# A change to a kernel

A Trainium2 kernel in Tile. Each change is traced through the code before it is run; then its result is given, and at the end why.

## The inputs

From the reference program:

~~~python
D_MODEL = 1024
BATCH = 1
SEQ = 512
DEPTH = 2
N_MIXERS = 2
N_A = (DEPTH + 1) // 2
N_B = DEPTH // 2
D_RNN = D_MODEL
LRU_BLOCKS = 16
LRU_BW = D_RNN // LRU_BLOCKS
LRU_CONV = 4
LRU_C = 8.0
RWKV_N = 64
RWKV_H = D_MODEL // RWKV_N
R_DECAY = 64
R_AAA = 64
R_GATE = 160
GN_EPS = 64e-5
D_FF = 3 * D_MODEL
FFN_CONV = 3
RMS_EPS = 1e-6
kernel_name = 'hybrid_rglru_rwkv7_convffn'
_drawn_inputs = setup_inputs
def setup_inputs(seed: int = 0) -> dict:
    key = jax.random.key(seed)
    ks = iter(jax.random.split(key, 48))
    f32 = jnp.float32
    nrm = lambda shape, scale: jax.random.normal(next(ks), shape, f32) * scale
    uni = lambda shape, lo, hi: jax.random.uniform(next(ks), shape, f32, lo, hi)
    d = D_MODEL
    u_a = uni((N_A, D_RNN), 0.9, 0.999)
    a_init = u_a ** (1.0 / LRU_C)
    return {
        'x': nrm((BATCH, SEQ, d), 1.0),
        'lru_norm': 1.0 + nrm((N_A, d), 0.02),
        'lru_w_in': nrm((N_A, d, 2 * D_RNN), d ** -0.5),
        'lru_b_in': nrm((N_A, 2 * D_RNN), 0.01),
        'lru_conv_w': nrm((N_A, LRU_CONV, D_RNN), LRU_CONV ** -0.5),
        'lru_conv_b': nrm((N_A, D_RNN), 0.01),
        'lru_gate_w': nrm((N_A, 2, LRU_BLOCKS, LRU_BW, LRU_BW), LRU_BW ** -0.5),
        'lru_gate_b': nrm((N_A, 2, LRU_BLOCKS, LRU_BW), 0.01),
        'lru_lambda': jnp.log(a_init) - jnp.log1p(-a_init),
        'lru_w_out': nrm((N_A, D_RNN, d), D_RNN ** -0.5),
        'lru_b_out': nrm((N_A, d), 0.01),
        'rwkv_norm': 1.0 + nrm((N_B, d), 0.02),
        'rwkv_mix': uni((N_B, 6, d), 0.0, 1.0),
        'rwkv_w_rkv': nrm((N_B, 3, d, d), d ** -0.5),
        'rwkv_w0': uni((N_B, d), -5.0, -1.0),
        'rwkv_w1': nrm((N_B, d, R_DECAY), d ** -0.5),
        'rwkv_w2': nrm((N_B, R_DECAY, d), 0.1 * R_DECAY ** -0.5),
        'rwkv_a0': nrm((N_B, d), 0.1),
        'rwkv_a1': nrm((N_B, d, R_AAA), d ** -0.5),
        'rwkv_a2': nrm((N_B, R_AAA, d), 0.1 * R_AAA ** -0.5),
        'rwkv_g1': nrm((N_B, d, R_GATE), d ** -0.5),
        'rwkv_g2': nrm((N_B, R_GATE, d), R_GATE ** -0.5),
        'rwkv_k_k': 0.85 + nrm((N_B, d), 0.05),
        'rwkv_k_a': 1.0 + nrm((N_B, d), 0.05),
        'rwkv_r_k': nrm((N_B, RWKV_H, RWKV_N), 0.1),
        'rwkv_ln_w': 1.0 + nrm((N_B, d), 0.02),
        'rwkv_ln_b': nrm((N_B, d), 0.01),
        'rwkv_w_out': nrm((N_B, d, d), d ** -0.5),
        'ffn_norm': 1.0 + nrm((DEPTH, d), 0.02),
        'ffn_w_up': nrm((DEPTH, d, 2 * D_FF), d ** -0.5),
        'ffn_conv_w': nrm((DEPTH, FFN_CONV, D_FF), FFN_CONV ** -0.5),
        'ffn_conv_b': nrm((DEPTH, D_FF), 0.01),
        'ffn_w_down': nrm((DEPTH, D_FF, d), D_FF ** -0.5),
        'final_norm': 1.0 + nrm((d,), 0.02),
    }
def setup_inputs(seed=0):
    import zlib
    import numpy as np
    out = dict(_drawn_inputs(seed))
    spreads = {}
    factors = {'lru_norm': 3.71,
     'lru_gate_b': 8.0,
     'lru_b_out': 16.467,
     'rwkv_norm': 3.418,
     'rwkv_w1': 8.0,
     'rwkv_w2': 8.0,
     'rwkv_a0': 2.97,
     'rwkv_a1': 3.14,
     'rwkv_a2': 3.123,
     'rwkv_k_k': 3.48,
     'rwkv_ln_w': 50.344,
     'rwkv_ln_b': 64.0,
     'ffn_conv_b': 28.751,
     'final_norm': 8.036,
     'ffn_norm': 8.0}
    for name, (base, spread) in spreads.items():
        noise = np.random.default_rng([zlib.crc32(name.encode()), seed]).standard_normal(out[name].shape)
        drawn = base * np.exp(spread * noise) if base else spread * noise
        out[name] = __import__('jax').numpy.asarray(drawn.astype(out[name].dtype))
    for name, factor in factors.items():
        out[name] = (out[name] * factor).astype(out[name].dtype)
    return out
~~~

## The kernel

This version passes the check below. Parts that the changes do not touch are left out, as marked.

~~~python
from contextlib import ExitStack
import concourse.bass as bass
import concourse.tile as tile
from concourse import mybir
from concourse.masks import make_identity
F32 = mybir.dt.float32
F32R = mybir.dt.float32r
AF = mybir.ActivationFunctionType
ALU = mybir.AluOpType
AX = mybir.AxisListType
PSUM = bass.MemoryType.PSUM
DRAM = bass.MemoryType.DRAM
P = 128
D = 1024
T = 512
KB = D // P
DFF = 3072
FB = DFF // P
C = 64
NC = T // C
EPS = 1e-6
GN_EPS = 64e-5
DECAY_C = 0.6065306597126334
N4 = 21
PARAMS = [
# ... lines 26 to 33 left out
class Kernel:
    def __init__(self, ctx, tc, I, out, upto=None):
        self.ctx, self.tc, self.nc, self.I, self.out, self.upto = ctx, tc, tc.nc, I, out, upto
    def mm3(self, ps, w, x, start, stop):
        nc = self.nc
        wh, wl = w
        xh, xl = x
        nc.tensor.matmul(ps, wh, xh, start=start, stop=False)
        nc.tensor.matmul(ps, wh, xl, start=False, stop=False)
        nc.tensor.matmul(ps, wl, xh, start=False, stop=stop)
    def push(self, task, lane=0):
        self.tasks[lane].append(task)
    def background(self, n, lane=0):
        tasks = self.tasks[lane]
        self.due[lane] += n
        while self.due[lane] >= 1:
            self.due[lane] -= 1
            while tasks and next(tasks[0], None) is None:
                tasks.pop(0)
    def drain(self):
        for lane, tasks in enumerate(self.tasks):
            while tasks:
                self.background(1, lane)
    def bank(self, name="ps"):
        return self.psum.tile([P, 512], F32, tag="bank", name=name, bufs=8)
    def b4(self, dt, shape, name):
        return self.xsp.tile([P] + list(shape), dt, tag="b4", name=name, bufs=N4)
    def pair(self, name):
        t = self.b4(F32R, (2, T), name)
        return t[:, 0], t[:, 1]
    def split(self, src, hi, lo, dve=False):
        (self.nc.vector.tensor_copy if dve else self.nc.scalar.copy)(hi, src)
        self.nc.vector.tensor_tensor(lo, src, hi.bitcast(F32), ALU.subtract)
    def plan_weights(self):
        I = self.I
        plan = []
        def add(w, r0, c0, k=2):
            plan.append((w[r0 : r0 + k * P, c0 : c0 + D // k].rearrange("(k p) c -> p k c", p=P), k))
        def full(w, groups, rows=8):
            for g in groups:
                for k in range(0, rows, 2):
                    add(w, k * P, g * 512)
        def ffn(l):
            up, dn = I["ffn_w_up"][l], I["ffn_w_down"][l]
            def gu(third):
                for sub in range(2):
                    for half in range(2):
                        for k in range(0, 8, 2):
                            add(up, k * P, half * DFF + third * 1024 + sub * 512)
            def dd(third):
                for g in range(2):
                    for k in range(0, 8, 2):
                        add(dn, third * 1024 + k * P, g * 512)
# ... lines 87 to 107 left out
    def weights_load(self, upto):
        while self.n_load < min(upto, len(self.plan)):
            i = self.n_load
            src, k = self.plan[i]
            raw = self.b4(F32, (k, D // k), f"raw{i}")
            self.nc.sync.dma_start(raw, src)
            self.loaded[i] = raw
            self.n_load += 1
    def weights_split(self, upto):
        while self.n_split < min(upto, len(self.plan)):
            i = self.n_split
            self.weights_load(i + 1)
            raw = self.loaded.pop(i)
            k = self.plan[i][1]
            hi = self.b4(F32R, (k, D // k), f"wh{i}")
            lo = self.b4(F32R, (k, D // k), f"wl{i}")
            self.split(raw, hi, lo)
            self.splitted[i] = (hi, lo)
            self.n_split += 1
    def next_weights(self):
        i = self.n_used
        self.weights_load(i + 3)
        self.weights_split(i + 2)
        self.n_used += 1
        return self.splitted.pop(i)
    def project_gen(self, xs, evac, nob=4, kb=8, kc=2, join=2):
        pss = [self.bank(f"acc{o}") for o in range(nob)]
        n = kb // kc
        for cs in [[c] for c in range(n - join)] + [list(range(max(n - join, 0), n))]:
            ws = [self.next_weights() for _ in cs]
            for o in range(nob):
                for c, (wh, wl) in zip(cs, ws):
                    for k in range(kc):
# ... lines 141 to 143 left out
                        if k % 2:
# ... lines 145 to 148 left out
                            yield c + 1 if last else c if half else 0
    def project(self, *args, after=None, rate=2, rate1=0, **kw):
        for c in self.project_gen(*args, **kw):
            self.background(rate)
            self.background(rate1, 1)
            if c and after:
                after(c - 1)
    def setup(self):
        self.tasks, self.due = ([], []), [0, 0]
        nc, tc, ctx = self.nc, self.tc, self.ctx
        self.const = ctx.enter_context(tc.tile_pool(name="const", bufs=1))
        self.psum = ctx.enter_context(tc.tile_pool(name="psum", bufs=1, space=PSUM))
        self.xsp = ctx.enter_context(tc.tile_pool(name="xsp", bufs=1))
        dram = ctx.enter_context(tc.tile_pool(name="dram", bufs=1, space=DRAM))
        self.xd = dram.tile([P, KB, T], F32, name="xd")
        self.tgd = dram.tile([160, T], F32, name="tgd")
        c = self.const
        self.x = c.tile([P, KB, T], F32, name="x")
        self.ident = c.tile([P, P], F32, name="ident")
        make_identity(nc, self.ident)
        self.inv_d = c.tile([P, 1], F32, name="inv_d")
        nc.vector.memset(self.inv_d, 1.0 / D)
        half = lambda i: slice(i * 64, i * 64 + 64)
        self.masks = ms = [c.tile([P, 2, C], F32, name=f"mask{q}") for q in range(2)]
        for q in range(2):
# ... lines 174 to 178 left out
        self.mhalf = c.tile([P, 1], F32, name="mhalf")
        nc.vector.memset(self.mhalf, -0.5)
        self.pv = c.tile([P, 4 * P], F32, name="pv")
# ... lines 182 to 187 left out
    def load_params(self):
        nc, I = self.nc, self.I
        raw = self.xsp.tile([P, 4, P], F32, tag="sq", name="pvraw", bufs=3)
# ... lines 191 to 203 left out
    def params_group(self, g):
        ps = self.bank("pvps")
        self.nc.tensor.transpose(ps[:, :P], self.pvraw[:, g, :], self.ident)
        self.nc.vector.tensor_copy(self.pv[:, g * P : (g + 1) * P], ps[:, :P])
    def params_rest(self):
        nc = self.nc
        for g in range(1, 4):
            self.params_group(g)
            yield 1
        self.om = self.const.tile([P, 48], F32, name="om")
        self.oka = self.const.tile([P, 8], F32, name="oka")
        self.nkk = self.const.tile([P, 8], F32, name="nkk")
        nc.vector.tensor_scalar(self.om, self.vec("rwkv_mix", 0, 48), -1.0, 1.0, ALU.mult, ALU.add)
        nc.vector.tensor_scalar(self.oka, self.vec("rwkv_k_a", 0, 8), -1.0, 1.0, ALU.mult, ALU.add)
        nc.vector.tensor_scalar(self.nkk, self.vec("rwkv_k_k", 0, 8), -1.0, None, ALU.mult)
        yield 1
    def vec(self, name, i, n=1):
        c = self.col[name] + i
        return self.pv[:, c : c + n]
    def norm_begin(self):
        self.sqacc = self.xsp.tile([P, T], F32, tag="sq", name="sqacc", bufs=3)
    def norm_block(self, cb, gain, room=None):
# ... lines 226 to 232 left out
        else:
            sq = self.xsp.tile([P, T], F32, tag="sq", name="sq", bufs=3)
# ... lines 235 to 237 left out
    def norm_end(self):
        nc = self.nc
        ps = self.bank("ssq")
        for b in range(4):
            nc.tensor.matmul(ps[:, b : b + 1], self.sqacc[:, b * P : (b + 1) * P], self.inv_d, start=True, stop=True)
        ms = self.xsp.tile([P, 4], F32, tag="ms", name="ms", bufs=2)
        nc.vector.tensor_scalar(ms, ps[:, :4], EPS, None, ALU.add)
        return self.inverse_root(ms)
    def inverse_root(self, ms):
        nc = self.nc
        rs = self.xsp.tile([P, 4], F32, tag="rs", name="rs", bufs=2)
        nc.gpsimd.tensor_tensor(rs, ms, self.mhalf.to_broadcast([P, 4]), ALU.pow)
        pb = self.bank("rbc")
        for b in range(4):
            nc.tensor.matmul(pb[:, b * P : (b + 1) * P], rs[:, b : b + 1].to_broadcast([P, P]), self.ident, start=True, stop=True)
        rb = self.xsp.tile([P, T], F32, tag="sq", name="rb", bufs=3)
        nc.scalar.copy(rb, pb)
        return rb
    def load_x(self):
# ... lines 257 to 259 left out
        ln = self.const.tile([P, 8], F32, name="ln")
        lnr = self.const.tile([8, P], F32, name="lnr")
# ... lines 262 to 267 left out
        ps = self.bank("lnps")
        nc.tensor.transpose(ps[:, :8], lnr, self.ident[0:8, 0:8])
        nc.vector.tensor_copy(ln, ps[:, :8])
        self.ssq = self.const.tile([P, 4, 4], F32, name="ssq4")
        xs = []
        def block(cb):
            ps = self.bank("xT")
            for b in range(4):
                nc.tensor.transpose(ps[:, b * P : (b + 1) * P], xin[cb // 2][:, b, cb % 2 * P : cb % 2 * P + P], self.ident)
            hi, lo = self.pair(f"xs{cb}")
            nc.scalar.mul(hi, ps, ln[:, cb : cb + 1])
            nc.vector.scalar_tensor_tensor(lo, ps, ln[:, cb : cb + 1], hi.bitcast(F32), ALU.mult, ALU.subtract)
            xs.append((hi, lo))
            nc.vector.tensor_copy(self.x[:, cb, :], ps)
        def squares(i):
            for b in range(4):
                sq = self.xsp.tile([P, 256], F32, tag="sq", name="sqin", bufs=3)
                self.tc.keep_in_program_order(nc.scalar.activation(sq, xin[i][:, b, :], AF.Square, accum_out=self.ssq[:, b, i : i + 1]))
        return xs, block, squares
    def lru(self):
        nc, tc, I = self.nc, self.tc, self.I
        xs, block, squares = self.load_x()
        with tc.tile_pool(name="lru", bufs=1) as pool:
            def t(tag, bufs, dt=F32, n=T):
                return pool.tile([P, n], dt, tag=tag, name=tag, bufs=bufs)
# ... lines 293 to 297 left out
            gh = pool.tile([P, 2, 8, P], F32R, name="gh")
            gl = pool.tile([P, 2, 8, P], F32R, name="gl")
            nsp, sp, hsp, cb2, nb = (pool.tile([P, 8], F32, name=n) for n in ("nsp8", "sp8", "hsp8", "cb2", "nb"))
            graws = []
            def gate_weights():
                lam = self.vec("lru_lambda", 0, 8)
                y, s, s2 = (pool.tile([P, 8], F32, name=n) for n in ("spy", "sps", "sps2"))
# ... lines 305 to 342 left out
            def first(c):
# ... lines 344 to 351 left out
                elif c == 2:
                    ms = self.xsp.tile([P, 4], F32, tag="ms", name="ms", bufs=2)
# ... lines 354 to 356 left out
            def take(b, ps):
                u = us[b] = t("u", 4, n=T + 3)
                nc.vector.tensor_copy(u[:, 0:3], nb[:, b : b + 1].to_broadcast([P, 3]))
                nc.vector.tensor_tensor(u[:, 3:], ps, rbs[0], ALU.mult)
            def gates(b):
                u = us.pop(b)
                xr = t("xr", 3)
                cw = lambda j: self.vec("lru_conv_w", j * 8 + b)
                nc.vector.tensor_scalar(xr, u[:, 0:T], cw(0), cb2[:, b : b + 1], ALU.mult, ALU.add)
                for j in range(1, 4):
# ... lines 367 to 384 left out
            def recur(bs):
                for b in bs:
                    nc.scalar.activation(st[b][2], st[b][2], AF.Sqrt)
                    nc.vector.tensor_tensor(st[b][1], st[b][1], st[b][2], ALU.mult)
                    yield 1
                for b in bs:
                    r, i, th = st[b]
                    nc.scalar.activation(r, r, AF.Exp, scale=nsp[:, b : b + 1])
                    nc.vector.scalar_tensor_tensor(i, r, 1.0, i, ALU.add, ALU.mult)
                    nc.vector.tensor_tensor_scan(i, r, i, 0.0, ALU.mult, ALU.add)
                    yield 1
            outs = {}
            yn = {}
            def branch(b, ps):
                yn[b] = t("yn", 4)
                nc.vector.tensor_tensor(yn[b], ps, rbs[0], ALU.mult)
            def gated(bs):
# ... lines 402 to 404 left out
                for b in bs:
# ... lines 406 to 409 left out
                    else:
                        ox = pool.tile([P, 2, T], F32R, tag="out", name="out", bufs=4)
# ... lines 412 to 415 left out
            for g in range(2):
                self.project(xs, lambda o, ps: take(g * 4 + o, ps), after=None if g else first, rate=1.5 if g else 1, join=2 if g else 1)
                for b in range(4):
                    self.push(gates(g * 4 + b))
                self.push(recur(range(g * 4, g * 4 + 4)))
            for g in range(2):
                self.project(xs, lambda o, ps: branch(g * 4 + o, ps), rate=1.6)
                self.push(gated(range(g * 4, g * 4 + 4)))
            xs2 = {}
            self.norm_begin()
            def fin(b, ps):
                xb = self.x[:, b, :]
                nc.vector.scalar_tensor_tensor(xb, ps, self.vec("lru_b_out", b), xb, ALU.add, ALU.add)
                xs2[b] = self.norm_block(b, self.vec("ffn_norm", b))
            for g in range(2):
                self.project(outs, lambda o, ps: fin(g * 4 + o, ps))
        return xs2
    def ffn(self, l, xs, finish, after=None):
        nc, tc = self.nc, self.tc
        last = l == 1
        with tc.tile_pool(name=f"ffn{l}", bufs=1) as pool:
            def t(tag, bufs, dt=F32, n=T):
                return pool.tile([P, n], dt, tag=tag, name=tag, bufs=bufs)
            rbs = []
            gpads = [pool.tile([P, T + 2], F32, name=f"gpad{i}") for i in range(2)]
# ... lines 441 to 443 left out
            if last:
                xtok = pool.tile([P, 4, D], F32, name="xtok")
            def by_tokens():
                for b in range(4):
                    for h in range(2):
                        ps = self.bank("xtk")
                        for j in range(4):
                            nc.tensor.transpose(ps[:, j * P : (j + 1) * P], self.x[:, h * 4 + j, b * P : (b + 1) * P], self.ident)
                        nc.scalar.copy(xtok[:, b, h * 512 : (h + 1) * 512], ps)
                        yield 1
            def start(c):
                if c == 1:
                    rbs.append(self.norm_end())
                    if last:
                        self.push(by_tokens())
            def gate_up(third):
                hid = []
                for sub in range(2):
                    ges = {}
                    def gate(o, ps):
                        fb = third * 8 + sub * 4 + o
                        gp = gpads[fb % 2]
                        nc.vector.tensor_tensor(gp[:, 2:], ps, rbs[0], ALU.mult)
                        cv = t("cv", 2)
                        cw = lambda j: self.vec(f"ffn_conv_w{l}", j * FB + fb)
                        nc.scalar.activation(cv, gp[:, 0:T], AF.Identity, bias=self.vec(f"ffn_conv_b{l}", fb), scale=cw(0))
                        for j in range(1, 3):
                            nc.vector.scalar_tensor_tensor(cv, gp[:, j : j + T], cw(j), cv, ALU.mult, ALU.add)
                        ges[o] = t("ge", 5)
                        nc.scalar.activation(ges[o], cv, AF.Gelu_apprx_tanh)
                    def up(o, ps):
                        un = t("un", 2)
                        nc.vector.tensor_tensor(un, ps, rbs[0], ALU.mult)
                        nc.vector.tensor_tensor(un, un, ges[o], ALU.mult)
                        if third == 1 and o % 2:
                            hh, hl = self.pair("hid")
                        else:
                            hx = pool.tile([P, 2, T], F32R, tag="hid", name="hid", bufs=12)
                            hh, hl = hx[:, 0], hx[:, 1]
                        self.split(un, hh, hl)
                        hid.append((hh, hl))
                    self.project(xs, gate, after=None if rbs else start, rate=0.5)
                    self.project(xs, up, rate=0.5)
                return hid
            def down(third, hid):
                final = third == 2
                for g in range(2):
# ... lines 491 to 511 left out
                    else:
                        def ev(o, ps):
                            b = g * 4 + o
                            xb = self.x[:, b, :]
                            nc.vector.tensor_tensor(xb, xb, ps, ALU.add)
                            if final:
                                finish(b, t)
                        self.project(hid, ev)
            h0 = gate_up(0)
            h1 = gate_up(1)
# ... lines 522 to 528 left out
            if not last:
                after()
    def lora_weights(self):
        nc, I = self.nc, self.I
        self.lora = {}
        def rows(name):
            return I[name][0].rearrange("(k p) c -> p k c", p=P)
        def scaled(t, raw, vec, i, n):
            v = vec[:, i * 8 : i * 8 + 8].unsqueeze(2).to_broadcast([P, KB, n])
            nc.vector.tensor_tensor(t, raw, v, ALU.mult)
# ... lines 539 to 570 left out
    def rwkv(self):
        nc, tc = self.nc, self.tc
        x = self.x
        with tc.tile_pool(name="rbig", bufs=1) as big:
            PC = big.tile([P, KB, NC], F32, name="PC")
            selk = big.tile([P, KB, 8], F32, name="selk")
            early = [big.tile([P, 2, 2, T], F32R, tag=f"LT{i}", name=f"early{i}", bufs=1) for i in range(2)]
            again = lambda name, *shape, dt=F32: big.tile([P] + list(shape), dt, tag=name, name=name, bufs=1)
            self.LT = lambda i: again(f"LT{i}", 32, C)
            with tc.tile_pool(name="rl", bufs=1) as pool:
                AR, BK = ([again(f"{part}{i}", 4, 4, 4 * C) for i in range(2)] for part in ("AR", "BK"))
                mk, mr = self.rwkv_lora_k(pool, AR, BK, early)
            LTs = {}
            with tc.tile_pool(name="rk", bufs=1) as pool:
                mv = self.rwkv_krv(pool, mk, mr, AR, BK, PC, selk, LTs)
            with tc.tile_pool(name="rch", bufs=1) as pool:
                return self.rwkv_chunks(pool, mv, AR, BK, PC, selk, LTs, again)
    def mix(self, i, cb, at=None, late=False, dve=False):
        nc, h = self.nc, self.x
        mt = self.xsp.tile([P, T], F32, tag="sq", name="mt", bufs=3)
# ... lines 591 to 597 left out
        nc.vector.scalar_tensor_tensor(mt[:, 1:], h[:, cb, : T - 1], self.vec("rwkv_mix", i * 8 + cb), mt[:, 1:], ALU.mult, ALU.add)
        hi, lo = at or self.pair("mix")
        self.split(mt, hi, lo, dve)
        return hi, lo
    def mixes(self, i, out):
        for cb in range(len(out), KB):
            out.append(self.mix(i, cb, late=True, dve=i == 0))
            yield 1
    @staticmethod
    def inner(t, b):
        return t[b // 4][:, b % 4, :, C : 3 * C].rearrange("p c (q t) -> p c q t", t=C)
    @staticmethod
    def outer(t, b):
        return t[b // 4][:, b % 4].rearrange("p c (q t) -> p c q t", t=C)[:, :, 0::3, :]
    @staticmethod
    def bytok(t):
        return t.rearrange("p (c q t) -> p c q t", q=2, t=C)
    def rwkv_lora(self, xs):
        nc = self.nc
        self.drain()
        L = self.lora
        w = lambda key, cb: (L[key][0][:, cb, :], L[key][1][:, cb, :])
        ps = {}
        self.mk, rbs = [], []
        def first(*keys):
            for key in keys:
                ps[key] = self.bank("l" + key)
            for cb in range(KB):
                for key in keys:
                    self.mm3(ps[key][0:64] if key == "g2" else ps[key], w(key, cb), xs[cb], cb == 0, cb == KB - 1)
                if cb == 3 and not rbs:
                    rbs.append(self.norm_end())
        def mixes(n):
            for cb in range(len(self.mk), n):
                nc.vector.scalar_tensor_tensor(self.x[:, cb, :], self.x[:, cb, :], self.vec("rwkv_norm", cb), rbs[0], ALU.mult, ALU.mult)
                self.mk.append(self.mix(1, cb))
        first("wa0", "wa1")
        mixes(4)
        first("g0", "g1")
        mixes(7)
        first("g2")
        rb = rbs[0]
        self.first = ps, rb
    def rwkv_lora_k(self, pool, AR, BK, early):
        nc, I = self.nc, self.I
        (ps, rb), mk = self.first, self.mk
        def shifted(cur, old, name):
            f = pool.tile([P, T], F32, tag="lf", name=name, bufs=2)
            g = pool.tile([P, T + 1], F32, tag="lo", name=name, bufs=1)
            nc.vector.memset(g[:, 0:1], 0.0)
            nc.vector.tensor_tensor(g[:, 1:], old, rb, ALU.mult)
            nc.vector.tensor_tensor(f, cur, rb, ALU.mult)
            nc.vector.tensor_tensor(f, f, g[:, 0:T], ALU.add)
            return f
        tw, ta = pool.tile([P, T], F32R, name="tw"), pool.tile([P, T], F32R, name="ta")
        f = shifted(ps["wa0"], ps["wa1"], "lwa")
        nc.scalar.activation(f[0:64, :], f[0:64, :], AF.Tanh)
        nc.scalar.copy(ta[64:128, :], f[64:128, :])
        nc.vector.tensor_tensor(ta[0:64, :], f[64:128, :], ta[64:128, :].bitcast(F32), ALU.subtract)
        nc.scalar.copy(tw[0:64, :], f[0:64, :])
        nc.vector.tensor_tensor(tw[64:128, :], f[0:64, :], tw[0:64, :].bitcast(F32), ALU.subtract)
        nc.vector.scalar_tensor_tensor(self.x[:, 7, :], self.x[:, 7, :], self.vec("rwkv_norm", 7), rb, ALU.mult, ALU.mult)
        mk.append(self.mix(1, 7))
        def gate():
            f1 = shifted(ps["g0"], ps["g1"], "lg")
            nc.scalar.activation(f1, f1, AF.Sigmoid)
            nc.sync.dma_start(self.tgd[0:P, :], f1)
            yield 1
            f2 = pool.tile([P, T], F32, tag="lf", name="lf2", bufs=2)[0:64]
            f3 = pool.tile([P, T + 1], F32, tag="lo", name="lf3", bufs=1)[0:32]
            nc.vector.tensor_tensor(f2, ps["g2"][0:64, :], rb[0:64], ALU.mult)
            nc.vector.memset(f3[:, 0:1], 0.0)
            nc.scalar.copy(f3[:, 1:], f2[32:64, :])
            nc.vector.tensor_tensor(f2[0:32], f2[0:32], f3[:, 0:T], ALU.add)
            nc.scalar.activation(f2[0:32], f2[0:32], AF.Sigmoid)
            nc.sync.dma_start(self.tgd[P:160, :], f2[0:32])
            yield 1
        def second():
            keep = pool.tile([P, 2, C], F32, name="keep")
            nc.vector.memset(keep, 1.0)
            nc.vector.memset(keep[:, :, 0:1], 0.0)
            kp = keep.rearrange("p q t -> p (q t)")
            ws = []
            for name, r in (("w2", 0), ("a2", 64)):
                raw = self.b4(F32, (D,), "l2raw")
                nc.sync.dma_start(raw[0:64, :], I["rwkv_" + name][0])
                nc.sync.dma_start(raw[64:128, :], I["rwkv_" + name][0])
                hi, lo = self.b4(F32R, (D,), "l2h"), self.b4(F32R, (D,), "l2l")
                nc.scalar.copy(hi, raw)
                nc.vector.tensor_tensor(lo[r : r + 64, :], raw[r : r + 64, :], hi[r : r + 64, :].bitcast(F32), ALU.subtract)
                ws.append((hi, lo))
                yield 1
            for _ in range(4):
                yield 1
            for b in range(KB):
                s = slice(b * P, (b + 1) * P)
                ps = self.bank("l2w")
                nc.tensor.matmul(ps, ws[0][0][:, s], tw, start=True, stop=False)
                nc.tensor.matmul(ps, ws[0][1][0:64, s], tw[0:64, :], start=False, stop=True)
                sg = pool.tile([P, T], F32, tag="sg", name="sg", bufs=2)
                nc.scalar.activation(sg, ps, AF.Sigmoid, bias=self.vec("rwkv_w0", b))
                yield 1
                for c in range(4):
                    nc.vector.tensor_tensor_scan(AR[b // 4][:, b % 4, c, C : 3 * C], kp, sg[:, c * P : (c + 1) * P], 0.0, ALU.mult, ALU.add)
                ps = self.bank("l2a")
                nc.tensor.matmul(ps, ws[1][0][:, s], ta, start=True, stop=False)
                nc.tensor.matmul(ps, ws[1][1][64:128, s], ta[64:128, :], start=False, stop=True)
                nc.scalar.activation(self.inner(BK, b), self.bytok(ps), AF.Sigmoid, bias=self.vec("rwkv_a0", b))
                yield 1
        self.push(second())
        mr = []
        def rest():
            for cb in range(4):
                v = early[cb // 2]
                mr.append(self.mix(0, cb, (v[:, cb % 2, 0], v[:, cb % 2, 1])))
                yield 1
        self.push(rest())
        self.push(gate())
        self.project(mk, lambda o, ps: nc.scalar.copy(self.outer(BK, o), self.bytok(ps)))
        self.drain()
        return mk, mr
    def rwkv_krv(self, pool, mk, mr, AR, BK, PC, selk, LTs):
        nc = self.nc
        def t(tag, bufs):
            return pool.tile([P, T], F32, tag=tag, name=tag, bufs=bufs)
        sel = pool.tile([P, 4, 8], F32, name="sel")
        nkk = pool.tile([P, KB, 8], F32, name="nkk")
        for m in (sel, selk, nkk):
            nc.gpsimd.memset(m, 0.0)
        for e in range(2):
            hb = slice(e * 64, e * 64 + 64)
            for b in range(4):
                nc.gpsimd.memset(sel[hb, b, 2 * b + e : 2 * b + e + 1], 1.0)
            for b in range(KB):
                c = 2 * (b % 4) + e
                nc.gpsimd.tensor_copy(selk[hb, b, c : c + 1], self.vec("rwkv_r_k", b)[hb])
                nc.gpsimd.tensor_copy(nkk[hb, b, c : c + 1], self.nkk[hb, b : b + 1])
        back = self.b4(F32, (KB, P), "back")
        for b in range(KB):
            psb = self.bank("back")
            nc.tensor.transpose(psb[0:8, 0:P], nkk[:, b, :], self.ident)
            nc.scalar.copy(back[0:8, b, :], psb[0:8, 0:P])
        ppads = [pool.tile([P, NC, C + 1], F32, name=f"ppad{i}") for i in range(2)]
        for pp in ppads:
            nc.vector.memset(pp[:, :, 0:1], 1.0)
        bytok = self.bytok
        def prepare(g):
            ssq = self.bank("ssq")
            for b in range(4):
                sq = t("tmp", 2)
                nc.scalar.activation(bytok(sq), self.outer(BK, g * 4 + b), AF.Square, scale=self.vec("rwkv_k_k", g * 4 + b))
                yield 1
                nc.tensor.matmul(ssq[0:8, :], sel[:, b, :], sq, start=b == 0, stop=b == 3)
            ss = t("tmp", 2)[0:8]
            nc.scalar.copy(ss, ssq[0:8])
            yield 1
            pt = self.bank("sst")
            for c in range(4):
                nc.tensor.transpose(pt[:, c * 8 : c * 8 + 8], ss[:, c * P : (c + 1) * P], self.ident[0:8, 0:8])
            n8 = pool.tile([P, 32], F32, tag="n8", name="n8", bufs=1)
            nc.vector.tensor_scalar(n8, pt[:, 0:32], 1e-24, None, ALU.max)
            nc.vector.reciprocal(n8, n8)
            yield 1
            pr = self.bank("rec")
            for c in range(4):
                nc.tensor.transpose(pr[0:8, c * P : (c + 1) * P], n8[:, c * 8 : c * 8 + 8], self.ident)
            rec = self.b4(F32, (T,), "rec")[0:8]
            nc.scalar.copy(rec, pr[0:8])
            for j in range(4):
                b = g * 4 + j
                pad = ppads[b % 2]
                pp = pad.rearrange("p (c q) t -> p c q t", q=2)
                Lc, rr, a, ko = self.inner(AR, b), self.outer(AR, b), self.inner(BK, b), self.outer(BK, b)
                pinv, fac, kp, kk = t("pinv", 2), t("fac", 1), t("kp", 1), t("tmp", 2)
                nc.scalar.activation(bytok(pinv), Lc, AF.Exp, scale=DECAY_C)
                if g == 0:
                    nc.vector.tensor_scalar(bytok(fac), a, self.vec("rwkv_k_a", b), self.oka[:, b : b + 1], ALU.mult, ALU.add)
                else:
                    nc.scalar.activation(bytok(fac), a, AF.Identity, bias=self.oka[:, b : b + 1], scale=self.vec("rwkv_k_a", b))
                nc.scalar.activation(pp[:, :, :, 1:], Lc, AF.Exp, scale=-DECAY_C)
                yield 1
                pb = self.bank("knb")
                nc.tensor.matmul(pb, back[0:8, b, :], rec, start=True, stop=True)
                (nc.scalar.copy if g else nc.vector.tensor_copy)(rr, pp[:, :, :, 1:])
                nc.vector.tensor_tensor(bytok(kp), ko, bytok(pinv), ALU.mult)
                nc.vector.scalar_tensor_tensor(a, a, self.vec("rwkv_k_k", b), bytok(kp), ALU.mult, ALU.mult)
                yield 1
                nc.vector.tensor_tensor(bytok(kk), ko, bytok(pb), ALU.mult)
                nc.vector.tensor_tensor(ko, bytok(kp), bytok(fac), ALU.mult)
                nc.vector.tensor_tensor(Lc, bytok(kk), pp[:, :, :, 0:C], ALU.mult)
                nc.scalar.copy(PC[:, b, :], pad[:, :, C])
                yield 1
        def ev_r(b, ps):
            rr = self.outer(AR, b)
            nc.vector.tensor_tensor(rr, bytok(ps), rr, ALU.mult)
        def trail(i, out, first):
            gen = self.mixes(i, out)
            return lambda c: [next(gen, None) for _ in range(first if c == 0 else 2)]
        self.push(prepare(0))
        mv = []
        self.project(mk, lambda o, ps: nc.scalar.copy(self.outer(BK, 4 + o), bytok(ps)), after=trail(0, mr, 4), rate=1)
        self.push(prepare(1))
        self.push(self.solve(0, AR, BK, LTs), 1)
        self.project(mr, lambda o, ps: ev_r(o, ps), rate=1.2, rate1=0.8)
        self.project(mr, lambda o, ps: ev_r(4 + o, ps), after=trail(2, mv, 2), rate=1.2, rate1=1.4)
        self.tasks[0].extend(self.tasks[1])
        self.tasks[1].clear()
        return mv
    def project_tokens(self, xs, evac):
        nc = self.nc
        pss = [self.bank(f"acc{o}").rearrange("p (e n) -> p e n", e=2) for o in range(2)]
        for c in range(2):
            wh, wl = self.next_weights()
            for b in range(4):
                s = slice(b * P, (b + 1) * P)
                ps = pss[b // 2][:, b % 2, :]
                for k in range(4):
                    kk = c * 4 + k
                    hh, hl = xs[kk]
                    nc.tensor.matmul(ps, hh[:, s], wh[:, k, :], start=kk + b % 2 == 0, stop=False)
                    nc.tensor.matmul(ps, hl[:, s], wh[:, k, :], start=False, stop=False)
                    nc.tensor.matmul(ps, hh[:, s], wl[:, k, :], start=False, stop=kk == 7 and b % 2 == 1)
                    if k % 2:
                        if kk == 7 and b % 2:
                            evac(b // 2, pss[b // 2])
                        yield 1
    def solve(self, H, AR, BK, LTs):
        nc = self.nc
        half = lambda i: slice(i * 64, i * 64 + 64)
        O = self.b4(F32, (32, 32), "O")
        D0 = self.b4(F32, (32, 32), "D0")
        by = lambda t, c, h: t.rearrange("p (c i h) t -> p c i h t", c=4, h=2)[:, c : c + 2, :, h, :]
        for c in range(0, 4, 2):
            for h in range(2):
                pv = self.bank("aab").rearrange("p (c i t) -> p c i t", c=2, t=C)
                for i in range(8):
                    for q in range(2):
                        w = slice((1 + q) * C, (2 + q) * C)
                        o = (half(h), i % 4, c + i // 4, w)
                        nc.tensor.matmul(pv[half(1 - q), i // 4, i % 4, :], BK[H][o], AR[H][o], start=True, stop=True, tile_position=(h * 64, 64 - q * 64))
                    if i % 4 == 3:
                        yield 1
                nc.scalar.copy(by(D0, c, h), pv[:, :, :, 0:32])
                for e in range(2):
                    lo, hi = slice(e * 64, e * 64 + 32), slice(e * 64 + 32, e * 64 + 64)
                    nc.scalar.copy(by(D0, c, h)[hi], pv[hi, :, :, 32:64])
                    nc.vector.tensor_copy(by(O, c, h)[lo], pv[lo, :, :, 32:64])
                yield 1
        A = self.b4(F32, (32, 32), "A")
        nc.vector.transpose(A, D0.rearrange("p u t -> p t u"))
        X = self.b4(F32, (32, 32), "X")
        nc.gpsimd.memset(X, 1.0)
        nc.gpsimd.affine_select(X, X, [[1, 32], [-1, 32]], ALU.is_equal, 0.0, base=0, channel_multiplier=0)
        for s in range(31):
            n, j = 31 - s, s + 1
            tmp = self.xsp.tile([P, T], F32, tag="sq", name="tmp", bufs=3)
            w = tmp[:, : n * j].rearrange("p (n j) -> p n j", j=j)
            nc.vector.tensor_tensor(w, A[:, s + 1 :, s : s + 1].to_broadcast([P, n, j]),
                                    X[:, s : s + 1, 0:j].to_broadcast([P, n, j]), ALU.mult)
            nc.vector.tensor_tensor(X[:, s + 1 :, 0:j], X[:, s + 1 :, 0:j], w, ALU.add)
            yield 1
        LT = LTs[H] = self.LT(H)
        nc.vector.transpose(LT[:, :, 0:32].rearrange("p u t -> p t u"), X)
        xn = self.b4(F32, (32, 32), "XN")
        nc.vector.transpose(xn.rearrange("p u s -> p s u"), X.rearrange("p t s -> p s t"))
        yield 1
        for q in range(2):
            hi = slice(q * 64 + 32, q * 64 + 64)
            nc.scalar.copy(LT[hi, :, 32:64], LT[hi, :, 0:32])
            nc.gpsimd.memset(LT[hi, :, 0:32], 0.0)
        yield 1
        m1 = self.b4(F32, (32, 32), "M1")
        for q in range(2):
            lo, hi = slice(q * 64, q * 64 + 32), slice(q * 64 + 32, q * 64 + 64)
            for g in range(2):
                us = slice(g * 16, g * 16 + 16)
                pv = self.bank("m1p").rearrange("p (u s) -> p u s", s=32)
                for u in range(16):
                    nc.tensor.matmul(pv[hi, u, :], O[lo, g * 16 + u, :], xn[lo, g * 16 + u, :], start=True, stop=True,
                                     tile_position=(q * 64, q * 64 + 32))
                nc.scalar.copy(m1[hi, us, :], pv[hi])
                yield 1
        for q in range(2):
            lo, hi = slice(q * 64, q * 64 + 32), slice(q * 64 + 32, q * 64 + 64)
            for g in range(2):
                us = slice(g * 16, g * 16 + 16)
                pv = self.bank("ltp").rearrange("p (u s) -> p u s", s=32)
                for u in range(16):
                    nc.tensor.matmul(pv[lo, u, :], m1[hi, g * 16 + u, :], LT[hi, g * 16 + u, 32:64], start=True, stop=True,
                                     tile_position=(q * 64 + 32, q * 64))
                nc.scalar.copy(LT[lo, us, 32:64], pv[lo])
                yield 1
    def rwkv_chunks(self, pool, mv, AR, BK, PC, selk, LTs, again):
        nc, I = self.nc, self.I
        V = self.x.rearrange("p k t -> p (k t)").rearrange("p (c n) -> p c n", c=4)
        half = lambda i: slice(i * 64, i * 64 + 64)
        states = [pool.tile([P, 4, P], F32, name=f"state{i}") for i in range(2)]
        for s in states:
            nc.gpsimd.memset(s, 0.0)
        lnws = []
        four = lambda ps: ps.rearrange("p (i t) -> p i t", t=P)
        sets, ytok = {}, {}
        bons = [pool.tile([P, 4, 8], F32, name=f"bon{i}") for i in range(2)]
        def tokens(g):
            n = g * 256
            return self.project_tokens(mv, lambda e, ps: nc.scalar.copy(V[:, 2 * e : 2 * e + 2, n : n + 256], ps))
        def load_lnw(H):
            t = pool.tile([P, 8, C], F32, tag="lnw", name="lnw", bufs=1)
            nc.sync.dma_start(t.rearrange("p b i -> p (b i)"), I["rwkv_ln_w"][0, H * 512 : H * 512 + 512].unsqueeze(0).to_broadcast([P, 512]))
            lnws.append(t)
        def where(n):
            H, c = n // NC, n % NC
            return H, c, c // 2, c % 2
        def prep_begin(n):
            M, tu = self.b4(F32, (2, 4, P), "M"), self.b4(F32, (2, 4, P), "tu")
            sets[n] = (M, tu[:, 0], tu[:, 1])
        def prep_s(n, h):
            H, c, c2, q = where(n)
            M = sets[n][0]
            ch = slice(q * P, (q + 1) * P)
            ps = four(self.bank("s"))
            for i in range(4):
                nc.tensor.matmul(ps[:, i, :], BK[H][half(h), i, c2, ch], AR[H][half(h), i, c2, ch], start=True, stop=True,
                                 tile_position=(h * 64, 0))
            mask = self.masks[q].rearrange("p z t -> p (z t)").unsqueeze(1).to_broadcast([P, 4, P])
            nc.vector.tensor_tensor(M[:, h], ps, mask, ALU.mult)
        def prep_t(n):
            H, c, c2, q = where(n)
            M, tok, uv = sets[n]
            ch = slice(q * P, (q + 1) * P)
            pt = four(self.bank("tr"))
            for i in range(4):
                nc.tensor.transpose(pt[:, i, :], BK[H][:, i, c2, ch], self.ident)
            nc.scalar.copy(tok, pt)
            nc.scalar.copy(uv[half(q)], V[half(q), c2, H * 512 : H * 512 + 512].rearrange("p (i t) -> p i t", t=P))
        def fill(i):
            for lane in range(2):
                self.background(self.fills[lane][i], lane)
        def step(n):
            H, c, c2, q = where(n)
            ch = slice(q * P, (q + 1) * P)
            M, tok, uv = sets.pop(n)
            kh, bh = half(q), half(1 - q)
            S, Sn = states[c % 2], states[1 - c % 2]
            more = n + 1 < 2 * NC
            pe = four(self.bank("pe"))
            for i in range(4):
                for h in range(2):
                    nc.tensor.matmul(pe[:, i, half(h)], M[kh, h, i, :], uv[kh, i, half(h)], start=i + h == 0,
                                     stop=c == 0 and i + h == 4, tile_position=(q * 64, 0))
            if c:
                for i in range(4):
                    nc.tensor.matmul(pe[:, i, :], AR[H][:, i, c2, ch], S[:, i, :], start=False, stop=i == 3)
            e1 = pool.tile([P, 4, P], F32, tag="e1", name="e1", bufs=2)
            nc.scalar.copy(e1, pe)
            if more:
                prep_begin(n + 1)
                prep_s(n + 1, 0)
            fill(0)
            pu = four(self.bank("pu"))
            for i in range(4):
                for h in range(2):
                    nc.tensor.matmul(pu[bh, i, half(h)], LTs[H][bh, c2 * 8 + i * 2 + h, :], e1[bh, i, half(h)], start=True, stop=True,
                                     tile_position=(64 - q * 64, 64 - q * 64))
            nc.scalar.copy(uv[bh], pu[bh])
            if more:
                prep_s(n + 1, 1)
                prep_t(n + 1)
            fill(1)
            if c < NC - 1:
                pd = four(self.bank("pd"))
                for i in range(4):
                    nc.tensor.matmul(pd[:, i, :], tok[:, i, :], uv[:, i, :], start=True, stop=True)
                for h in range(2):
                    s, p = Sn[half(h), :, half(h)], pd[half(h), :, half(h)]
                    w = PC[half(h), H * 4 : H * 4 + 4, c : c + 1].to_broadcast([64, 4, C])
                    if c:
                        nc.vector.tensor_tensor(s, p, S[half(h), :, half(h)], ALU.add)
                        nc.vector.tensor_tensor(s, s, w, ALU.mult)
                    else:
                        nc.vector.tensor_tensor(s, p, w, ALU.mult)
            py = four(self.bank("py"))
            for i in range(4):
                for h in range(2):
                    nc.tensor.matmul(py[kh, i, half(h)], M[bh, h, i, q * 64 : q * 64 + 64], uv[bh, i, half(h)], start=True, stop=True,
                                     tile_position=(64 - q * 64, q * 64))
            if q == 0:
                ytok[H, c2] = pool.tile([P, 4, P], F32, tag="ytok", name="ytok", bufs=3)
            nc.vector.tensor_tensor(ytok[H, c2][kh], py[kh], e1[kh], ALU.add)
            fill(2)
        def tail(H, c2):
            y = ytok[H, c2].rearrange("p b (h i) -> p (b h) i", h=2)
            wide = lambda ap: ap.unsqueeze(2).to_broadcast([P, 8, C])
            sm = lambda name: self.xsp.tile([P, 8, C], F32, tag="sq", name=name, bufs=3)
            mu, var = (pool.tile([P, 8], F32, tag=k, name=k, bufs=2) for k in ("mu", "var"))
            nc.vector.tensor_reduce(mu, y, AX.X, ALU.add)
            nc.vector.scalar_tensor_tensor(y, wide(mu), -1.0 / C, y, ALU.mult, ALU.add)
            sq = sm("ysq")
            nc.scalar.activation(sq, y, AF.Square)
            vv = V[:, c2, H * 512 : H * 512 + 512].rearrange("p (b i) -> p b i", i=C)
            bv = sm("bv")
            nc.gpsimd.tensor_tensor(bv, vv, wide(bons[H][:, c2, :]), ALU.mult)
            nc.vector.tensor_reduce(var, sq, AX.X, ALU.add)
            nc.vector.tensor_scalar(var, var, 1.0 / C, GN_EPS, ALU.mult, ALU.add)
            nc.gpsimd.tensor_tensor(mu, var, self.mhalf.to_broadcast([P, 8]), ALU.pow)
# ... lines 1003 to 1017 left out
        def bonus(H):
            pn = self.bank("bon")
            for i in range(4):
                b = H * 4 + i
                pr = self.xsp.tile([P, T], F32, tag="sq", name="pr", bufs=3)
                nc.vector.tensor_tensor(self.bytok(pr), self.outer(AR, b), self.outer(BK, b), ALU.mult)
                yield 1
                nc.tensor.matmul(pn[0:8, :], selk[:, b, :], pr, start=i == 0, stop=i == 3)
            bt = self.xsp.tile([P, T], F32, tag="sq", name="bt", bufs=3)
            nc.scalar.copy(bt[0:8, :], pn[0:8, :])
            yield 1
            pt = self.bank("bont")
            for c in range(4):
                nc.tensor.transpose(pt[:, c * 8 : c * 8 + 8], bt[0:8, c * P : (c + 1) * P], self.ident[0:8, 0:8])
            nc.scalar.copy(bons[H], pt[:, 0:32].rearrange("p (c h) -> p c h", h=8))
            yield 1
        def gate_weights():
# ... lines 1035 to 1046 left out
            ts = self.b4(F32R, (T,), "tgs2")[0:64]
            nc.scalar.copy(ts, tg2[0:64])
            nc.vector.tensor_tensor(ts[32:64], tg2[32:64], ts[32:64].bitcast(F32), ALU.subtract)
            g2.extend([tgs, ts])
# ... lines 1051 to 1056 left out
        def gate_mm(b):
            tgs, ts, (ah, al), (bh, bl) = g2
            s = slice(b * P, (b + 1) * P)
            ps = self.bank("pgt")
            self.mm3(ps, (ah[:, s], al[:, s]), tgs, True, False)
            nc.tensor.matmul(ps, bh[0:64, s], ts, start=False, stop=False)
            nc.tensor.matmul(ps, bl[0:32, s], ts[0:32, :], start=False, stop=True)
            return ps
        def gate_mul(b, ps):
            yb = self.xsp.tile([P, T], F32, tag="sq", name="yg", bufs=3)
            nc.vector.tensor_tensor(yb.rearrange("p (c t) -> p c t", c=4), y[:, b], ps.rearrange("p (c t) -> p c t", c=4), ALU.mult)
            if b % 4 == 0:
                yv.append(again(f"BK{b // 4}", 4, 2, T, dt=F32R))
            ys[b] = yv[-1][:, b % 4, 0], yv[-1][:, b % 4, 1]
            self.split(yb, *ys[b])
        def first_half():
            for b in range(4):
                gate_mul(b, gate_mm(b))
                yield 1
            nc.sync.dma_start(xr, self.xd)
            xs = [ys[b] for b in range(4)]
            def ev(b, ps):
                nc.vector.tensor_tensor(xr[:, b, :], xr[:, b, :], ps, ALU.add)
            for g in range(4):
                yield from self.project_gen(xs, lambda o, ps: ev(g * 2 + o, ps), 2, 4, 4)
        N = 2 * NC
        load_lnw(0)
# ... lines 1084 to 1096 left out
        self.push(bonus(0))
        self.push(self.solve(1, AR, BK, LTs))
        self.push(bonus(1))
        self.push(gate_weights())
# ... lines 1101 to 1130 left out
        def fin(b, ps):
            nc.vector.tensor_tensor(self.x[:, b, :], xr[:, b, :], ps, ALU.add)
            xs[b] = self.norm_block(b, self.vec("ffn_norm", 8 + b))
        yb = [ys[4 + b] for b in range(4)]
        for g in range(4):
            self.project(yb, lambda o, ps: fin(g * 2 + o, ps), 2, 4, 4)
        return xs
    def dump(self):
        self.nc.sync.dma_start(self.out, self.x)
    def run(self):
# ... lines 1141 to 1147 left out
        def spill(b, t):
            nc.sync.dma_start(self.xd[:, b, :], self.x[:, b, :])
            if b < 4:
                w = t("hid", 12, F32R, 2 * T)
                room = w[:, 0:T], w[:, T:]
            else:
                tag, n = (("ge", 5), ("ge", 5), ("cv", 2), ("un", 2))[b - 4]
                room = t(tag, n, F32R), t(tag, n, F32R)
            hs.append(self.norm_block(b, self.vec("rwkv_norm", b), room))
        self.ffn(0, xs, spill, lambda: self.rwkv_lora(hs))
        if self.upto == "ffn0":
            return self.dump()
# ... lines 1160 to 1163 left out
        def finish(b, g, xt, pool):
            if not fgs:
                fgs.append(pool.tile([P, D], F32, name="fg"))
                nc.gpsimd.dma_start(fgs[0], self.I["final_norm"].unsqueeze(0).to_broadcast([P, D]))
                fgs.append(pool.tile([P, 4, 4], F32, name="fss"))
            fg, ss = fgs[0], fgs[1][:, b]
            half = lambda t, i: t[:, i * 512 : (i + 1) * 512]
            sq = self.xsp.tile([P, T], F32, tag="sq", name="fsq", bufs=3)
            nc.scalar.activation(sq, half(xt, g), AF.Square, accum_out=ss[:, g : g + 1])
# ... lines 1173 to 1181 left out
def hybrid_kernel(tc, I, out, upto=None):
    with ExitStack() as ctx:
        Kernel(ctx, tc, I, out, upto).run()
_INS = ["x", "lru_norm", "lru_w_in", "lru_b_in", "lru_conv_w", "lru_conv_b", "lru_gate_w", "lru_gate_b", "lru_lambda",
# ... lines 1186 to 1188 left out
def kernel(**inputs):
# ... lines 1190 to 1194 left out
    for name in _INS:
        a = _np.ascontiguousarray(inputs[name])
        arrays[f"in_{name}_dram"] = a
        aps[name] = nc.dram_tensor(f"in_{name}_dram", a.shape, mybir.dt.from_np(a.dtype), kind="ExternalInput").ap()
    out = nc.dram_tensor("out_0_dram", (1, T, D), F32, kind="ExternalOutput").ap()
# ... lines 1200 to 1204 left out
~~~

## The check

Each version is built for the chip and then run in the instruction-level simulator with its race detector on. The run must end, and the outputs must be finite and agree with the reference within bounds. A version can fail by a data race, a semaphore race, a deadlock, NaN or inf, wrong values, a read of memory that it has not written, or a refusal by the build. The simulator fills memory that was never written with NaN and refuses most reads of bytes that still belong to an earlier tile. Tile gives a tile its slot at its first write; tiles of one tag take their slots in the order in which the code first writes them, while other ready work may be reordered; a deadlock over slots is found when the kernel is built. The race detector takes semaphore waits and drains, with what follows from them, as order. Queue order serves between TensorE's matmuls and transposes, except in the row-tile case below; on another engine it does not order a compute instruction's write after an earlier compute instruction's read, whatever the distance. It also counts as data races, when nothing orders them, two engines on one PSUM bank and 32-partition quadrant, reads included; two matmuls from different row tiles of one tiling mode into one bank and quadrant; and two Pool instructions in which different Q7 cores both read or both write the same 16 partitions, the cores being counted from each operand's start partition. A wait on an engine's compute instruction covers its earlier compute instructions. Most reads of SBUF or PSUM bytes last written under another tensor's name are refused, padding included.

## Change 1, to the kernel above

~~~diff
--- before.py
+++ after.py
@@ -798,8 +798,8 @@
         self.project(mk, lambda o, ps: nc.scalar.copy(self.outer(BK, 4 + o), bytok(ps)), after=trail(0, mr, 4), rate=1)
         self.push(prepare(1))
         self.push(self.solve(0, AR, BK, LTs), 1)
-        self.project(mr, lambda o, ps: ev_r(o, ps), rate=1.2, rate1=0.8)
-        self.project(mr, lambda o, ps: ev_r(4 + o, ps), after=trail(2, mv, 2), rate=1.2, rate1=1.4)
+        self.project(mr, lambda o, ps: ev_r(o, ps), rate=1.2, rate1=2.4)
+        self.project(mr, lambda o, ps: ev_r(4 + o, ps), after=trail(2, mv, 2), rate=1.2, rate1=2.4)
         self.tasks[0].extend(self.tasks[1])
         self.tasks[1].clear()
         return mv
~~~

### Trace

1. The diff, in order.
   - Hunk 1, line 1: `self.project(mr, ... ev_r(o, ps) ...)` has `rate1` 0.8 -> 2.4.
   - Hunk 1, line 2: the second `project(mr, ...)` has `rate1` 1.4 -> 2.4.
   - Only the pace of lane 1, `solve(0, AR, BK, LTs)`, moves. It touches inner columns of `AR[0]`/`BK[0]`, tags `bank`, `b4`, `sq` and `LT0` (shared with `early0`). No shape changes.

2. Trips per project. The `yield` sits directly under `if k % 2:`. With `kc=2`, `nob=4` and n = 4 chunks, that is 16 yields. Lines 145 to 148 are left out, but the indentation puts the yield outside any further branch.

3. Where does `prepare(0)` stand when `solve(0)` starts? Its yields are 4 (squares), 1 (`ss`), 1 (`n8`), then 3 for each j: 18 in all. For j=3:
   - yield 16 follows the `pp` Exp;
   - yield 17 follows `scalar_tensor_tensor(a, a, ...)`;
   - yield 18 follows `tensor_tensor(Lc, bytok(kk), pp[:, :, :, 0:C], ALU.mult)`.

   `rwkv_lora_k` ends in `self.drain()`, so lane 0 holds only `prepare(0)`. `project(mk, ..., rate=1)` gives 16 advances, leaving j=3 without its `a` and `Lc` updates.

4. Carry in `due[0]`. The lru projects add 16, 24 and 2 x 25.6 = 51.2; the default rate 2, the 0.5 rates (8 each) and `drain` add whole numbers. The fraction is about 0.2. Some ffn lines are left out; a different fraction matters only from 0.8 up. `due[1]` has had only 0 or whole numbers, so its fraction is 0.

5. Old schedule, first `project(mr)`.
   - Yield 1: lane 0 at 1.4 makes advance 17; lane 1 at 0.8 does nothing.
   - Yield 2: lane 0 at 1.6 makes advance 18, then lane 1 at 1.6 makes solve step 1.

   `Lc` for b=3 is traced just ahead of its reader.

6. New schedule.
   - Yield 1: lane 0 makes advance 17 only; lane 1 at 2.4 makes solve steps 1 and 2.
   - Yield 2: advance 18, then lane 1 at 2.8 makes steps 3 and 4.

   Steps 1 and 2 run `nc.tensor.matmul(pv[...], BK[H][o], AR[H][o], ...)` for c=0, h=0, i = 0..7 with `i % 4` as block. i=3 and i=7 read block 3, columns C..3C: `inner(AR, 3)` in chunk pairs 0 and 1. The write of `Lc` is traced after both.

7. Does dependency tracking mend that? Tile orders by traced accesses, so the later `Lc` write becomes a write after these reads. The matmuls get the old contents: the `tensor_tensor_scan` sums of `sg`. Those bytes are written under the same tile, so there is no uninitialised read and no race, only the wrong operand.

8. How wrong? The proper product pairs `a` (k·k_k·pinv, unnormalised) with `kk`, which carries the reciprocal of the squared norm through `rec`. The stale operand is a positive running sum lacking that factor. Estimate: k about 3, `k_k` about 3, a gate near 0.5 give BK entries near 4 before `pinv`; sigmoid decays around 0.1 give L near 0.1·t. Over 64 rows of random sign, an entry of A is about 5t, times `pinv` growth.

9. Effect in the substitution. For s in 0..30 the loop does `X[:, s+1:, 0:j] += A·X`, multiplying growth at each step. Roughly 5^31 · 31! is 10^21 · 10^33; even after many decades for random signs it stays well past fp32's 3·10^38. Rows 32..63 of the chunk are larger still. Inf arises in X, and inf minus inf or inf times 0 gives NaN. It goes through `LT`, then `pu`, `uv` and the state to the outputs.

10. Tag `LT0` against `early0`. `LT` is first written at solve step 44 (12 + 31 yields before it). At 2.4 per yield that is yield 19, third of the second project, o=2, chunk 0. o=3 still reads `mr[0]`, `mr[1]` from `early0`. Does this lock? The LT write waits for `early0` to be released, while the o=3 matmuls need neither LT nor the banks behind it, and their weights are already split. Other ready work may be scheduled past the stalled write; a cycle is not found.

11. Tag `b4`. O, D0, A and X come earlier; later XN and M1 replace D0 and A, and neither first write needs LT. Live solve tiles stay at four or fewer, as before. The full 21-slot order involves unseen lines; no lock shows.

12. PSUM. Live `bank` tiles each have their own bank and `tile_position` values are untouched, so faster pacing brings no new same-bank pair among live tiles.

13. Weighing. The certain fault is step 6: head 6's first two chunk pairs are built from unmultiplied decay sums. By magnitude this should overflow into inf/NaN before any comparison; finite wrong values are the alternative, and a slot deadlock around `LT0` a smaller one. Forecast: failure by NaN or inf.

Verdict before the run: it produces NaN or inf (chance of passing: 4 in 100).

### Result

The version produced NaN or inf.

~~~text
NonfiniteError: tmp_5209 has 48 nonfinite elements, 0.1953125%
~~~

## Trying a fix

Step 6 found it. 48 nonfinite elements at 0.1953125% make 24,576, or 128 x 192. Only s = 7 (n = 24, j = 8; or s = 23, swapped) gives that `tmp` width: the substitution overflows. The repair must trace `prepare(0)` to its end before `solve(0)`, whatever `rate1` is.

~~~diff
--- before.py
+++ after.py
@@ -797,4 +797,5 @@
         mv = []
         self.project(mk, lambda o, ps: nc.scalar.copy(self.outer(BK, 4 + o), bytok(ps)), after=trail(0, mr, 4), rate=1)
+        self.drain()
         self.push(prepare(1))
         self.push(self.solve(0, AR, BK, LTs), 1)
~~~

`drain` makes advances 17 and 18 before `solve(0)` is pushed, so its matmuls read the finished `Lc` of block 3 and both rates of 2.4 stay. Lane 1 is empty there and `due[0]` keeps its fraction. `prepare(1)` moves two advances earlier, which shifts its `bank`, `tmp` and `b4` first writes slightly. The failing version was already built with `LT0` at the same yield, so a slot deadlock is a small risk. Something in the left-out lines remains possible. Chance of passing: 86 in 100.

The patched version passed the check.

The pass confirms that finishing `prepare(0)` before `solve(0)` is pushed cures the fault with both `rate1=2.4` values kept; the patched version was not run on a chip. The last two advances are no longer interleaved with the first `mr` projection's yields. `self.background(2)` in the same place would make the same two advances, but it rests on the count of 16. The pass does not isolate the arithmetic of the overflow.

## Why change 1 failed

The deciding rule comes from the code: the generators' trace order fixes which value a read gets, and Tile then faithfully orders the late write after that read. In the passing kernel `rate1=0.8` protected these lines, because it put solve step 1 just after advance 18. A chip would be harmed too, because the built program itself carries the wrong operand.

The trace in hindsight. Step 6 decided it, on the counts of steps 2 to 4.

Step 2 inferred its yields around left-out lines, and step 4 took whole-number ffn contributions partly unseen. Steps 8 and 9 were magnitude guesses; the size of the reported tile places the overflow in the substitution, but does not confirm the entry size of 5t.

The runs settle step 10's doubt about `LT0` and step 11's about `b4`. The failing version was built and ran as far as the substitution, and the patched version keeps the pace of 2.4 and passes, so no slot deadlock arises in either. The check stopped at `tmp`, so step 9's onward path through `LT` and the state was not observed.

To carry over. When a change alters the pace of interleaved generators, count the producer's yields, the advances already made and the fractional carry, or drain the producer first, so that each in-place update is traced before the consumer's first read of those bytes that needs it. Automatic dependencies preserve a wrong trace order instead of correcting it.
